# A change to a kernel

A Trainium2 kernel in raw Bass. Each change is traced through the code before it is run; then its result is given, and at the end why.

## The inputs

From the reference program:

~~~python
D_MODEL = 1024
BATCH = 1
SEQ = 512
DEPTH = 1
DEC_BATCH = 1
DEC_SEQ = 32
PAST_LEN = 128
CHUNK = 64
WINDOW = 128
WIN_CHUNKS = WINDOW // CHUNK
BAND = (WIN_CHUNKS + 1) * CHUNK
D_MIX = D_MODEL
HEAD_DIM = 64
N_HEADS = 8
N_KV_HEADS = 2
GQA_GROUP = N_HEADS // N_KV_HEADS
D_ATTN = N_HEADS * HEAD_DIM
D_KV = N_KV_HEADS * HEAD_DIM
D_CONV = D_MIX - D_ATTN
CONV_WIDTH = 3
D_FF = 2816
D_PLE = 256
RMS_EPS = 1e-6
ATTN_SCALE = HEAD_DIM ** -0.5
Q_END = D_ATTN
K_END = Q_END + D_KV
V_END = K_END + D_KV
B_END = V_END + D_CONV
C_END = B_END + D_CONV
D_IN = C_END + D_CONV
kernel_name = 'hymba_swa_sink_shortconv_macaron_ple_step'
_drawn_inputs = setup_inputs
def setup_inputs(seed: int = 0) -> dict:
    key = jax.random.key(seed)
    ks = iter(jax.random.split(key, 40))
    nrm = lambda shape, scale=1.0: jax.random.normal(next(ks), shape, jnp.float32) * scale
    gain = lambda dim: 1.0 + nrm((DEPTH, dim), 0.01)
    return {
        'x_prompt': nrm((BATCH, SEQ, D_MODEL)),
        'x_sample': nrm((DEC_BATCH, DEC_SEQ, D_MODEL)),
        'cache_attn_k': nrm((DEPTH, DEC_BATCH, WINDOW, N_KV_HEADS, HEAD_DIM)),
        'cache_attn_v': nrm((DEPTH, DEC_BATCH, WINDOW, N_KV_HEADS, HEAD_DIM)),
        'cache_conv': nrm((DEPTH, DEC_BATCH, CONV_WIDTH - 1, D_CONV)),
        'p_prompt': nrm((DEPTH, BATCH, SEQ, D_PLE)),
        'p_sample': nrm((DEPTH, DEC_BATCH, DEC_SEQ, D_PLE)),
        'norm_ffn1_pre': gain(D_MODEL),
        'w_ffn1_gate_up': nrm((DEPTH, D_MODEL, 2 * D_FF), D_MODEL ** -0.5),
        'w_ffn1_down': nrm((DEPTH, D_FF, D_MODEL), D_FF ** -0.5),
        'norm_ffn1_post': gain(D_MODEL),
        'norm_mix_pre': gain(D_MODEL),
        'w_in': nrm((DEPTH, D_MODEL, D_IN), D_MODEL ** -0.5),
        'conv_w': nrm((DEPTH, CONV_WIDTH, D_CONV), CONV_WIDTH ** -0.5),
        'attn_sinks': nrm((DEPTH, N_HEADS), 0.5),
        'norm_attn_out': gain(D_ATTN),
        'norm_conv_out': gain(D_CONV),
        'w_out': nrm((DEPTH, D_MIX, D_MODEL), D_MIX ** -0.5),
        'norm_mix_post': gain(D_MODEL),
        'norm_ffn2_pre': gain(D_MODEL),
        'w_ffn2_gate_up': nrm((DEPTH, D_MODEL, 2 * D_FF), D_MODEL ** -0.5),
        'w_ffn2_down': nrm((DEPTH, D_FF, D_MODEL), D_FF ** -0.5),
        'norm_ffn2_post': gain(D_MODEL),
        'norm_ple_pre': gain(D_MODEL),
        'w_ple_gate': nrm((DEPTH, D_MODEL, D_MODEL), D_MODEL ** -0.5),
        'w_ple_proj': nrm((DEPTH, D_PLE, D_MODEL), D_PLE ** -0.5),
        'norm_ple_post': gain(D_MODEL),
    }
def setup_inputs(seed=0):
    import zlib
    import numpy as np
    out = dict(_drawn_inputs(seed))
    spreads = {}
    factors = {'norm_ffn1_pre': 5.996,
     'norm_ffn1_post': 8.0,
     'norm_mix_pre': 3.765,
     'attn_sinks': 64.0,
     'norm_attn_out': 198.06,
     'norm_conv_out': 198.196,
     'norm_mix_post': 46.658,
     'norm_ffn2_pre': 197.291,
     'norm_ffn2_post': 200.0,
     'norm_ple_pre': 171.639,
     'norm_ple_post': 200.0,
     'cache_conv': 4.669}
    for name, (base, spread) in spreads.items():
        noise = np.random.default_rng([zlib.crc32(name.encode()), seed]).standard_normal(out[name].shape)
        drawn = base * np.exp(spread * noise) if base else spread * noise
        out[name] = __import__('jax').numpy.asarray(drawn.astype(out[name].dtype))
    for name, factor in factors.items():
        out[name] = (out[name] * factor).astype(out[name].dtype)
    return out
~~~

## The kernel

This version passes the check below. Parts that the changes do not touch are left out, as marked.

~~~python
from contextlib import ExitStack
import concourse.bass as bass
from concourse import mybir
F32 = mybir.dt.float32
F32R = mybir.dt.float32r
ALU = mybir.AluOpType
ACT = mybir.ActivationFunctionType
AX_X = mybir.AxisListType.X
P = 128
SLOTS = 4
MAXK = 11
A, B = 0, 1
def encoder_layer(nc, t):
    SEQ, D = t["x_prompt"].shape[1:]
    DEC = t["x_sample"].shape[1]
    T = SEQ + DEC
    HT = T // 2
    KD = D // P
    FF = t["w_ffn1_down"].shape[1]
    KF = FF // P
    WINDOW = t["cache_attn_k"].shape[2]
    KP = t["p_prompt"].shape[3] // P
    DA = t["norm_attn_out"].shape[1]
    KA = DA // P
    CHUNK, DH = 64, 64
    SCALE = DH ** -0.5
# ... lines 27 to 29 left out
    XT = SEQ // P + 1
# ... lines 31 to 47 left out
    UP_GROUPS, DOWN_GROUPS = KF // 2, KD // 2
# ... lines 49 to 59 left out
    SQ0 = {"start": 0, "down1": 16, "mix": 48, "out": 64, "down2": 96, "ple": 128}
    Y0 = {"down1": 0, "out": 2 * KD, "down2": 4 * KD}
    PAIR0 = {"up1": 0, "up2": 2 * KF, "ple": 4 * KF}
    HALF0 = {"down1": 0, "down2": KD}
    SUM0 = {"start": 0, "down1": 2, "mix": 6, "out": 10, "down2": 14, "ple": 18}
    SUMMED = [8, 16, 30, 38, 40, 48, 52, 56, 60, 64, 76, 84, 88, 96, 110, 118, 120, 128, 140, 144]
# ... lines 66 to 70 left out
    with ctx:
        def sb(name, shape, dt=F32):
            return ctx.enter_context(nc.sbuf_tensor(name, shape, dt))
        def sem(name):
            return ctx.enter_context(nc.semaphore(name))
        def overlay(shapes):
            with ExitStack() as o:
                return [o.enter_context(nc.sbuf_tensor(n, s, d)) for n, s, d in shapes]
        r = sb("r", [P, KD, T])
        x_hi = sb("x_hi", [P, KD, T], F32R)
        y_down, = overlay([("y_down", [P, KD, T], F32)])
        x_lo = sb("x_lo", [P, KD, T], F32R)
# ... lines 83 to 86 left out
        ssq = sb("ssq", [P, 2, HT])
# ... lines 88 to 91 left out
        ones = sb("ones", [P, P])
        gT = sb("gT", [P, nrows])
        eps = sb("eps", [P, 1])
        x_tok, g_rows = overlay([("x_tok", [P, XT, D], F32), ("g_rows", [nrows, P], F32)])
        (m_hi, ac, zq, cv, cinp, zk, zv, v_band, probs, probs_t, k_cache, v_cache, k_new, k_own, v_own,
         conv_rows, conv_new, rmix, ssm, sinks, sink, nsink, mx, nm, se, es, rs, den) = overlay([
             ("m_hi", [P, KD, T], F32R),
             ("ac", [P, KD, T], F32),
             ("zq", [P, KA * T], F32), ("cv", [P, KA, T + 2], F32),
             ("cinp", [P, KA, T + 4], F32),
             ("zk", [P, T + WINDOW], F32),
             ("zv", [P, T], F32), ("v_band", [P, NCH, P], F32),
             ("probs", [P, 2, 2, 3 * CHUNK], F32), ("probs_t", [P, 2, 4, P], F32),
             ("k_cache", [P, P], F32), ("v_cache", [P, P], F32), ("k_new", [P, P], F32),
             ("k_own", [DEC, P], F32), ("v_own", [DEC, P], F32),
             ("conv_rows", [P, 2, 2, KA], F32), ("conv_new", [4 * KA, P], F32),
             ("rmix", [P, 2, HT], F32), ("ssm", [P, 4, HT], F32),
             ("sinks", [P, 8], F32), ("sink", [P, 3, 2], F32), ("nsink", [P, 3, 2], F32),
             ("mx", [P, 2, 2], F32), ("nm", [P, 2, 2], F32), ("se", [P, 2, 2], F32),
# ... lines 111 to 119 stand in the diff
        misc = ctx.enter_context(nc.psum_tensor("misc", [P, 4, 512], F32))
        bO, bS, bT = misc[:, 1, :], misc[:, 2, :], misc[:, 3, :]
        w_loaded = [sem(f"w_loaded{s}") for s in range(SLOTS)]
        hi_made, lo_made, half_used = sem("hi_made"), sem("lo_made"), sem("half_used")
        unit_done = sem("unit_done")
        x_in = [sem(f"x_in{i}") for i in range(XT)]
        g_in, cache_in, sink_in, p_in = sem("g_in"), sem("cache_in"), sem("sink_in"), sem("p_in")
        consts, turned_g, g_made = sem("consts"), sem("turned_g"), sem("g_made")
        x_turned, r_loaded = sem("x_turned"), sem("r_loaded")
        y_scaled, r_ready, x_hi_made, x_ready = sem("y_scaled"), sem("r_ready"), sem("x_hi_made"), sem("x_ready")
        squared, summed, sum_done = sem("squared"), sem("summed"), sem("sum_done")
        rooted, inverted = sem("rooted"), sem("inverted")
        g_scaled, gate_act, u_scaled = sem("g_scaled"), sem("gate_act"), sem("u_scaled")
        h_made, h_hi_made = sem("h_made"), sem("h_hi_made")
        h_ready = [sem("h_readyA"), sem("h_readyB")]
        y_ready = sem("y_ready")
        z_ready, z_part, conv_step = sem("z_ready"), sem("z_part"), sem("conv_step")
        rows_made, padded, sinks_made = sem("rows_made"), sem("padded"), sem("sinks_made")
        turned_v, band_ready, conv_turned, conv_out = sem("turned_v"), sem("band_ready"), sem("conv_turned"), sem("conv_out")
        scored, max_made, neg_max, sink_arg = sem("scored"), sem("max_made"), sem("neg_max"), sem("sink_arg")
        exp_made, den_made, den_inv, probs_ready = sem("exp_made"), sem("den_made"), sem("den_inv"), sem("probs_ready")
# ... lines 141 to 147 stand in the diff
            c = TASKS[d][0]
            return WINDOW + DEC if c == "sample" else min(c + 1, 3) * CHUNK
        def segments(d):
            c = TASKS[d][0]
            if c == "sample":
                return [(0, WINDOW, 0, v_cache[:]), (WINDOW, DEC, 1, v_own[:])]
            if c == 0:
                return [(0, CHUNK, 1, v_band[0:CHUNK, 0])]
# ... lines 156 to 164 left out
        def chunk_loads(c):
            s, j, slot = stage_of[c], c - C0[stage_of[c]], raw[:, c % SLOTS]
            cols = slice(j * P, j * P + P)
# ... lines 168 to 177 left out
            if s == "out":
                return [(slot[e * DH:(e + 1) * DH, 0:KA, :],
                         w_out[e * DA // 2:(e + 1) * DA // 2, cols].rearrange("(k p) n -> p k n", p=DH))
                        for e in range(2)] + \
                       [(slot[:, KA:KD, :], w_out[DA:D, cols].rearrange("(k p) n -> p k n", p=P))]
            return [(slot[:, 0:KD, :], w_gate[:, cols].rearrange("(k p) n -> p k n", p=P)),
                    (slot[:, KD:KD + KP, :], w_proj[:, cols].rearrange("(k p) n -> p k n", p=P))]
        def used(c):
# ... lines 186 to 191 left out
            if s == "ple":
                return unit_done, U0[s] + 4 * PLE_UNITS.index((j // 2, B)) + 2 + j % 2 + 1, 8
# ... lines 194 to 196 left out
        def psum(n):
            return bank[:, n % 4, 0:HT]
        def half(tile, k, h):
            return tile[:, k, h * HT:(h + 1) * HT]
        def gain(name, k):
            return gT[:, COL[name] + k:COL[name] + k + 1]
        def p_parts(dst, n):
            if n == KP:
# ... lines 205 to 215 stand in the diff
            return 0 if SUM0["mix"] <= n < SUM0["out"] else sum_half(n)
        def sum_bank(n):
            return misc[:, sum_place(n), 0:HT]
        block = ctx.enter_context(nc.Block())
        @block.sync
        def _(sp):
            def load_up(s, i):
                for j in range(4):
                    c = C0[s] + j
                    if isinstance(i, int):
                        if c + 4 * i >= SLOTS:
                            sp.wait_ge(lo_made, c + 4 * i - SLOTS + 1)
                    else:
                        sp.wait_ge(lo_made, i * 4 + (c - SLOTS + 1))
                    sp.dma_start(raw[:, c % SLOTS, 0:KD, :], up[s][j % 2, i * 2 + j // 2])\
                        .then_inc(w_loaded[c % SLOTS], 16)
            def load_down(s, i):
                for j in range(4):
                    c = C0[s] + j
                    sp.wait_ge(lo_made, i * 4 + (c - SLOTS + 1))
                    sp.dma_start(raw[:, c % SLOTS], down[s][i * 2 + j // 2, j % 2])\
                        .then_inc(w_loaded[c % SLOTS], 16)
            def load_short(cs):
                for c in cs:
                    sp.wait_ge(lo_made, c - SLOTS + 1)
                    for dst, src in chunk_loads(c):
                        sp.dma_start(dst, src).then_inc(w_loaded[c % SLOTS], 16)
            for i in range(XT - 1):
                sp.dma_start(x_tok[:, i, :], t["x_prompt"][0, i * P:(i + 1) * P, :]).then_inc(x_in[i], 16)
            sp.dma_start(x_tok[0:DEC, XT - 1, :], t["x_sample"][0]).then_inc(x_in[XT - 1], 16)
            for s, d in (("up1", "down1"), ("up2", "down2")):
                load_up(s, 0)
                with sp.Fori(1, UP_GROUPS) as i:
                    load_up(s, i)
                with sp.Fori(0, DOWN_GROUPS) as i:
                    load_down(d, i)
                if s == "up1":
                    load_short(range(C0["mix"], C0["up2"]))
            load_short(range(C0["ple"], C0["ple"] + SLOTS))
            sp.wait_ge(unit_done, U0["ple"] - 2)
            sp.dma_start(p_tok[:, 0:XT - 1, 0:KP * P], t["p_prompt"][0, 0].rearrange("(i p) n -> p i n", p=P))\
# ... lines 257 to 270 stand in the diff
            nc.gpsimd.memset(eps[:], EPS).then_inc(consts, 1)
            nc.gpsimd.memset(ident[:], 0.0).then_inc(consts, 1)
            pool.wait_ge(consts, 3)
            nc.gpsimd.affine_select(out=ident[:], in_=ident[:], compare_op=ALU.not_equal, fill=1.0, base=0,
                                    pattern=[[-1, P]], channel_multiplier=1).then_inc(consts, 1)
            def add(s, dst, first, i=0, per=0):
                pool.wait_ge(squared, i * per + (s + 1))
                if first:
                    nc.gpsimd.tensor_copy(dst, sq[:, s % 2, :]).then_inc(summed, 1)
                else:
                    pool.wait_ge(summed, i * per + s)
                    nc.gpsimd.tensor_tensor(dst, dst, sq[:, s % 2, :], ALU.add).then_inc(summed, 1)
            def run(s, h, n, fresh):
                for k in range(n):
                    add(s + k, ssq[:, h, :], fresh and k == 0)
            def groups(s0, per_half, n_groups):
                run(s0, A, per_half, True)
                run(s0 + per_half, B, per_half, True)
                if n_groups > 3:
                    with pool.Fori(1, n_groups - 1) as i:
                        for j in range(2 * per_half):
                            add(s0 + j, ssq[:, j // per_half, :], False, i, 2 * per_half)
                last = s0 + 2 * per_half * (n_groups - 1)
                return last
            def last_group(s, per_half):
                for h in (A, B):
# ... lines 297 to 299 left out
            run(SQ0["start"], A, KD, True)
            run(SQ0["start"] + KD, B, KD, True)
# ... lines 302 to 316 left out
        def _(act):
            def split_hi(c, i=0):
# ... lines 319 to 323 left out
                nc.scalar.activation(w_hi[:, s, 0:n, :], raw[:, s, 0:n, :], ACT.Copy).then_inc(hi_made, 1)
            def square(src, s, i=0, per=0):
                if s >= 2:
                    act.wait_ge(summed, i * per + (s - 1))
                return nc.scalar.activation(sq[:, s % 2, :], src, ACT.Square)
            def root(n, size):
                act.wait_ge(sum_done, n + 1)
                nc.scalar.activation(sum_bank(n), sum_bank(n), ACT.Sqrt, bias=eps[:], scale=1.0 / size)\
                    .then_inc(rooted, 1)
            def chain(ci, h, s, after={}):
# ... lines 334 to 336 left out
                for k in range(KD):
                    if post is None:
                        act.wait_ge(r_loaded, k + 1 if h == A else KD + 1)
                    else:
                        act.wait_ge(r_ready, 16 * (ci - 1) + 8 * h + k + 1)
                    nc.scalar.activation(half(x_hi, k, h), half(r, k, h), ACT.Copy, scale=gain(pre, k))\
                        .then_inc(x_hi_made, 1)
                    square(half(r, k, h), s + k).then_inc(squared, 1)
                    if k in after:
                        after[k]()
            def up_gate(s, h, j, i):
                act.wait_ge(g_scaled, i * 4 + (PAIR0[s] + 2 * h + j + 1))
                nc.scalar.activation(tG[:, j, :], tG[:, j, :], ACT.Silu).then_inc(gate_act, 1)
            def up_hi(s, h, j, i):
                p0 = PAIR0[s] + 2 * h + j
                act.wait_ge(h_made, i * 4 + (p0 + 1))
                nc.scalar.activation(half(h_hi, i * 2 + j, h), tU[:, j, :], ACT.Copy).then_inc(h_hi_made, 1)
            def evacuate(u, y_tile, s, i=0):
                act.wait_ge(unit_done, i * 4 + (u + 1))
                square(psum(u), s, i, 4).then_inc(squared, 1)
                nc.scalar.activation(y_tile, psum(u), ACT.Copy).then_inc(y_ready, 1)
# ... lines 358 to 392 left out
            def up_stage(s, ci, s_b, n_pre):
# ... lines 394 to 404 left out
                last = UP_GROUPS - 1
                group(g0 + 4 * last, lambda h, j: up_pair(s, h, j, last))
            def down_stage(s, ci):
                g0, s0, n0, last = C0[s], SQ0[s], SUM0[s], DOWN_GROUPS - 1
# ... lines 409 to 423 left out
            for at, n, src in gain_rows:
                act.dma_start(g_rows[at:at + n, :], src).then_inc(g_in, 16)
# ... lines 426 to 448 left out
            def softmax_exp(d):
                b, n = d % 2, task_keys(d)
                act.wait_ge(neg_max, d + 1)
                for g in range(2):
                    nc.scalar.activation(probs[:, b, g, 0:n], bS[:, g * 192:g * 192 + n], ACT.Exp,
                                         bias=nm[:, b, g:g + 1], scale=SCALE, accum_out=rs[:, b, g:g + 1])
# ... lines 455 to 464 left out
            def mix_squares(n):
                kind, h = n % 2, n // 2
                for k in range(KA):
# ... lines 468 to 471 left out
                    square(half(ac, kind * KA + k, h), SQ0["mix"] + n * KA + k).then_inc(squared, 1)
            def mix_his(n):
                kind, h = n % 2, n // 2
                for k in range(KA):
                    act.wait_ge(m_scaled, n * KA + k + 1)
                    nc.scalar.activation(half(m_hi, kind * KA + k, h), half(ac, kind * KA + k, h), ACT.Copy,
                                         scale=gain("norm_conv_out" if kind else "norm_attn_out", k))\
# ... lines 479 to 486 left out
            nc.scalar.activation(v_band[:, 0:4, :], bS.rearrange("p (m c) -> p m c", m=4), ACT.Copy).then_inc(band_ready, 1)
            act.wait_ge(turned_v, 2)
            nc.scalar.activation(v_band[:, 4:7, :], bT[:, 0:3 * P].rearrange("p (m c) -> p m c", m=3), ACT.Copy)
            nc.scalar.activation(v_band[0:CHUNK, 7, :], bT[0:CHUNK, 3 * P:4 * P], ACT.Copy).then_inc(band_ready, 1)
# ... lines 491 to 494 left out
            nc.scalar.activation(k_own[:], bS[0:DEC, 3 * P:4 * P], ACT.Copy).then_inc(band_ready, 1)
# ... lines 496 to 499 left out
            act.dma_start(t["new_k_sample"].rearrange(flat)[WINDOW - DEC:WINDOW, :], k_own[:]).then_inc(state_stored, 16)
            act.dma_start(t["new_v_sample"].rearrange(flat)[WINDOW - DEC:WINDOW, :], v_own[:]).then_inc(state_stored, 16)
# ... lines 502 to 527 left out
            nc.scalar.activation(conv_new[:], bT[0:4 * KA, 0:P], ACT.Copy).then_inc(conv_out, 1)
# ... lines 529 to 535 left out
            def out_evacuate(i, h, j):
                for m in (2 * j, 2 * j + 1):
                    evacuate(U0["out"] + 8 * i + 4 * h + m, half(y_out, 4 * i + m, h),
                             SQ0["out"] + 8 * i + (4 + KD * i) * h + m)
            group(C0["out"], lambda h, j: out_evacuate(0, h, j))
            last_group(C0["out"] + 4, lambda h, j: out_evacuate(1, h, j), 2, SQ0["out"] + 12, SUM0["out"], False)
            act.wait_ge(state_stored, 16 * 8)
            up_stage("up2", 2, SQ0["down2"] - KD, SUM0["out"] + 3)
            down_stage("down2", 3)
            def ple_gate(g):
                for m in range(2):
                    act.wait_ge(g_scaled, 4 * KF + 2 * g + m + 1)
                    nc.scalar.activation(tG[:, m, :], tG[:, m, :], ACT.Sigmoid).then_inc(gate_act, 1)
            def ple_square(g):
# ... lines 550 to 579 stand in the diff
            def split_lo(c, i=0):
                n, s = width_of[c], c % SLOTS
                dve.wait_ge(hi_made, i * 4 + (c + 1))
                nc.vector.tensor_tensor(w_lo[:, s, 0:n, :], raw[:, s, 0:n, :], w_hi[:, s, 0:n, :].bitcast(F32),
                                        ALU.subtract).then_inc(lo_made, 1)
            def invert(n, dst):
                dve.wait_ge(rooted, n + 1)
                nc.vector.reciprocal(dst, sum_bank(n)).then_inc(inverted, 1)
                dve.wait_ge(inverted, n + 1)
            def chain_r(ci, h, y, n, after={}):
                post, e0 = CHAIN[ci][0], 16 * (ci - 1) + 8 * h
                def scale(k):
                    nc.vector.tensor_tensor(half(y, k, h), sum_bank(n), half(y, k, h), ALU.mult).then_inc(y_scaled, 1)
                invert(n, sum_bank(n))
                scale(0)
                for k in range(KD):
                    if k + 1 < KD:
                        scale(k + 1)
                    dve.wait_ge(y_scaled, e0 + k + 1)
                    nc.vector.scalar_tensor_tensor(half(r, k, h), half(y, k, h), gain(post, k), half(r, k, h),
                                                   ALU.mult, ALU.add).then_inc(r_ready, 1)
                    if k in after:
                        after[k]()
            def chain_lo(ci, h, ks=range(KD)):
                for k in ks:
                    dve.wait_ge(x_hi_made, 16 * ci + 8 * h + k + 1)
                    nc.vector.scalar_tensor_tensor(half(x_lo, k, h), half(r, k, h), gain(CHAIN[ci][1], k),
                                                   half(x_hi, k, h).bitcast(F32), ALU.mult, ALU.subtract)\
                        .then_inc(x_ready, 1)
            def up_scale(s, h, j, i):
                u = U0[s] + 4 * h + 2 * j
                dve.wait_ge(unit_done, i * 8 + (u + 1))
                nc.vector.tensor_tensor(tG[:, j, :], psum(u), rpre[:, h, :], ALU.mult).then_inc(g_scaled, 1)
                dve.wait_ge(unit_done, i * 8 + (u + 2))
                nc.vector.tensor_tensor(tU[:, j, :], psum(u + 1), rpre[:, h, :], ALU.mult).then_inc(u_scaled, 1)
            def up_hidden(s, h, j, i):
# ... lines 616 to 618 left out
                nc.vector.tensor_tensor(tU[:, j, :], tG[:, j, :], tU[:, j, :], ALU.mult).then_inc(h_made, 1)
# ... lines 620 to 635 left out
            def up_stage(s, ci, y, n_pre):
                g0, last = C0[s], UP_GROUPS - 1
# ... lines 638 to 651 left out
            def p_lo(n):
# ... lines 653 to 655 left out
                i.then_inc(p_ready, 1)
# ... lines 657 to 674 left out
            def down_stage(s, ci):
                g0, last = C0[s], DOWN_GROUPS - 1
# ... lines 677 to 681 left out
            nc.vector.tensor_copy(gT[:], bank[:, 0, 0:nrows]).then_inc(g_made, 1)
            dve.wait_ge(g_made, 1)
            for n in ("norm_ffn1_post", "norm_ffn2_post"):
                g = gT[:, COL[n]:COL[n] + KD]
                nc.vector.tensor_scalar(g, g, 0.5, None, ALU.mult).then_inc(g_made, 1)
            for k in range(KD):
                dve.wait_ge(x_turned, k + 1)
                nc.vector.tensor_copy(r[:, k, 0:SEQ], misc[:, k % 3, :]).then_inc(r_loaded, 1)
# ... lines 690 to 701 left out
            def evacuate(v):
# ... lines 703 to 705 left out
                ps, scale = psum(u), rpre[:, h, :]
                if kind == "v":
                    nc.vector.tensor_tensor(zv[:, h * HT:(h + 1) * HT], ps, scale, ALU.mult).then_inc(z_ready, 1)
                    return
                if kind == "q":
                    q_prompt = zq[:, 0:KA * SEQ].rearrange("p (c k n) -> p k c n", k=KA, n=CHUNK)[:, j]
                    q_sample = zq[:, KA * SEQ:KA * T].rearrange("p (k n) -> p k n", k=KA)[:, j]
                    whole, rest = divmod(HT, CHUNK)
# ... lines 714 to 719 left out
                    for a, b, dst in pieces:
                        src, by = ps[:, a:b], scale[:, a:b]
                        if len(dst.shape) == 3:
                            src, by = (z.rearrange("p (c n) -> p c n", n=CHUNK) for z in (src, by))
# ... lines 724 to 727 left out
                if kind in "xb":
                    tmp = (tG if kind == "x" else tU)[:, count["part"] % 2, :]
                    nc.vector.tensor_tensor(tmp, ps, scale, ALU.mult).then_inc(z_part, 1)
                    count["part"] += 1
                    dve.wait_ge(z_part, count["part"])
# ... lines 733 to 736 left out
                for n, (a, b) in enumerate(ranges):
# ... lines 738 to 745 left out
                    if kind == "x":
                        dst = cinp[:, j, token + pad:token + pad + b - a]
                        i = nc.vector.tensor_tensor(dst, dst, tmp[:, a:b], ALU.mult)
                    if kind == "b":
                        src = cv[:, j, token + pad - 2:token + pad - 2 + b - a]
                        i = nc.vector.tensor_tensor(ac[:, KA + j, token:token + b - a], src, tmp[:, a:b], ALU.mult)
                i.then_inc(z_ready, 1)
                if kind == "x":
# ... lines 754 to 757 left out
                    dst = cv[:, j, a:a + n]
                    for tap in range(3):
                        src, w = cinp[:, j, a + tap:a + tap + n], gain("conv_w", tap * KA + j)
# ... lines 761 to 768 left out
            def softmax_max(d):
# ... lines 770 to 777 left out
                nc.vector.tensor_tensor(se[:, b, :], sink[:, p, :], nm[:, b, :], ALU.add).then_inc(sink_arg, 1)
            def softmax_scale(d):
                b, n = d % 2, task_keys(d)
                dve.wait_ge(exp_made, d + 1)
                nc.vector.tensor_tensor(den[:, b, :], rs[:, b, :], es[:, b, :], ALU.add).then_inc(den_made, 1)
                dve.wait_ge(den_made, d + 1)
                nc.vector.reciprocal(den[:, b, :], den[:, b, :]).then_inc(den_inv, 1)
# ... lines 785 to 789 left out
            def attention_out(d):
                c, p = TASKS[d]
                dve.wait_ge(pv_done, d + 1)
                if c == "sample":
                    dst = ac[:, 0:KA, SEQ:T]
                else:
                    dst = ac[:, 2 * p:2 * p + 2, c * CHUNK:(c + 1) * CHUNK]
                nc.vector.tensor_copy(dst, bO[:, 0:P].rearrange("p (t n) -> p t n", n=dst.shape[2]))\
                    .then_inc(attn_ready, 1)
            def mix_norm(n):
# ... lines 800 to 802 left out
                def scale(k):
                    src = half(ac, kind * KA + k, h)
                    nc.vector.tensor_tensor(src, src, rmix[:, kind, :], ALU.mult).then_inc(m_scaled, 1)
# ... lines 806 to 832 left out
            nc.vector.tensor_scalar(nsink[:], sink[:], -1.0, None, ALU.mult).then_inc(sinks_made, 1)
            dve.wait_ge(sinks_made, 7)
            for v in range(20):
# ... lines 836 to 842 left out
                if v == 15:
                    for s, at in enumerate((SEQ, T + 2)):
# ... lines 845 to 857 left out
            last_group(C0["out"] + 4, 2, y_out, SUM0["out"], False)
            up_stage("up2", 2, y_out, SUM0["out"] + 3)
            down_stage("down2", 3)
            def ple_gate(g):
                dve.wait_ge(h_made, PAIR0["ple"] + 2 * g)
                for m in range(2):
                    u = U0["ple"] + 4 * g + m
                    dve.wait_ge(unit_done, u + 1)
                    nc.vector.tensor_tensor(tG[:, m, :], psum(u), rpre[:, PLE_UNITS[g][1], :], ALU.mult)\
                        .then_inc(g_scaled, 1)
            def ple_mul(g):
                i, h = PLE_UNITS[g]
                for m in range(2):
                    u = U0["ple"] + 4 * g + 2 + m
# ... lines 872 to 877 stand in the diff
            chain_lo(3, B)
            ple_mul(1)
            invert(SUM0["down2"] + 3, rpre[:, B, :])
            for g in range(2, 2 * DOWN_GROUPS):
                ple_gate(g)
                ple_mul(g)
# ... lines 884 to 896 stand in the diff
                n = len(tiles)
                for k, (slot, kk, hi, lo) in enumerate(tiles):
                    if hooks and k in hooks:
                        hooks[k]()
                    wh, wl = w_hi[:, slot, kk, :], w_lo[:, slot, kk, :]
                    nc.tensor.matmul(psum(u), wh, hi, start=(k == 0), stop=False)
                    nc.tensor.matmul(psum(u), wh, lo, start=False, stop=False)
                    mm = nc.tensor.matmul(psum(u), wl, hi, start=False, stop=(k == n - 1))
                    if marks and k in marks:
                        mm.then_inc(marks[k], 1)
                mm.then_inc(unit_done, 1)
            def all_sums(n, size=None):
                pe.wait_ge(summed, SUMMED[n])
                last = [m for m in range(n) if sum_place(m) == sum_place(n)]
                if last:
                    pe.wait_ge(inverted, last[-1] + 1)
                k = n - SUM0["mix"]
                src = ssm[:, k, :] if 0 <= k < 4 else ssq[:, sum_half(n), :]
                nc.tensor.matmul(sum_bank(n), ones[:], src, start=True, stop=True).then_inc(sum_done, 1)
            def hi_pass(pair, x_hi, h, wait, hooks={}):
                for k in range(KD):
# ... lines 918 to 920 left out
                    for u, c, ready in pair:
                        if k == 0:
                            ready()
                        for w in (w_hi, w_lo):
                            nc.tensor.matmul(psum(u), w[:, c % SLOTS, k, :], half(x_hi, k, h),
                                             start=(k == 0 and w is w_hi), stop=False)
            def lo_pass(u, c, x_lo, h, wait=None):
                for k in range(KD):
                    if wait:
                        wait(k)
                    mm = nc.tensor.matmul(psum(u), w_hi[:, c % SLOTS, k, :], half(x_lo, k, h),
                                          start=False, stop=(k == KD - 1))
                mm.then_inc(unit_done, 1)
# ... lines 934 to 943 left out
            def up_ready(s, i, h, pos):
                if h == A:
                    pe.wait_ge(lo_made, i * 4 + (C0[s] + pos + 1))
                if not (isinstance(i, int) and i == 0 and h == A):
                    pe.wait_ge(g_scaled if pos % 2 == 0 else u_scaled, i * 4 + (PAIR0[s] + 2 * h + pos // 2 - 2 + 1))
# ... lines 949 to 963 left out
            def down_group(s, i, up_s, hooks_b={}):
                for h in (A, B):
                    if isinstance(i, int) and i == 0:
                        pe.wait_ge(h_ready[h], KF * (1 if s == "down1" else 2))
                    for m in range(2):
# ... lines 969 to 977 left out
                        tiles = [((c + k // MAXK) % SLOTS, k % MAXK, half(h_hi, k, h), half(h_lo, k, h))
# ... lines 979 to 981 left out
            def down_stage(s, up_s, hooks_b):
                last = DOWN_GROUPS - 1
# ... lines 984 to 987 left out
            def turn(dst, src, n=P):
                return nc.tensor.transpose(dst, src, ident[0:n, 0:n])
            pe.wait_ge(consts, 4)
            pe.wait_ge(g_in, 16 * 13)
            turn(bank[:, 0, 0:nrows], g_rows[:], nrows).then_inc(turned_g, 1)
            for k in range(KD):
                if k >= 3:
                    pe.wait_ge(r_loaded, k - 2)
                for i in range(XT - 1):
                    if k == 0:
                        pe.wait_ge(x_in[i], 16)
                    tr = turn(misc[:, k % 3, i * P:(i + 1) * P], x_tok[:, i, k * P:(k + 1) * P])
                tr.then_inc(x_turned, 1)
            pe.wait_ge(x_in[XT - 1], 16)
            for k in range(KD):
                tr = turn(bT[:, k * DEC:(k + 1) * DEC], x_tok[0:DEC, XT - 1, k * P:(k + 1) * P], DEC)
            tr.then_inc(x_turned, 1)
# ... lines 1005 to 1007 left out
            def scores(d, g):
# ... lines 1009 to 1019 left out
                mm = nc.tensor.matmul(bS[:, g * 192:g * 192 + task_keys(d)], q, keys, start=True, stop=True)
                mm.then_inc(scored, 1)
            def turn_probs(d):
# ... lines 1023 to 1025 left out
                for first, rows, place, _ in segments(d):
                    for g in range(2):
                        at = (2 * place + g) * P
                        tr = turn(bT[0:rows, at:at + P], probs[:, d % 2, g, first:first + rows])
                tr.then_inc(turned_p, 1)
            def weigh(d):
# ... lines 1032 to 1035 left out
                for g in range(2):
                    for n, (_, rows, place, values) in enumerate(segs):
                        mm = nc.tensor.matmul(bO[g * DH:(g + 1) * DH, 0:P], values[:, g * DH:(g + 1) * DH],
                                              probs_t[0:rows, d % 2, 2 * place + g, :],
                                              start=(n == 0), stop=(n == len(segs) - 1))
                mm.then_inc(pv_done, 1)
            def turn_kv(part):
                if part == 0:
                    pe.wait_ge(z_ready, 8)
                    for m in range(4):
                        tr = turn(bS[:, m * P:(m + 1) * P], zv[:, m * CHUNK:m * CHUNK + P])
                    tr.then_inc(turned_v, 1)
                    for m in range(4, 7):
                        tr = turn(bT[:, (m - 4) * P:(m - 3) * P], zv[:, m * CHUNK:m * CHUNK + P])
                    turn(bT[0:CHUNK, 3 * P:4 * P], zv[:, 7 * CHUNK:SEQ]).then_inc(turned_v, 1)
                else:
# ... lines 1052 to 1056 left out
                    turn(bS[0:DEC, 3 * P:4 * P], zk[:, SEQ + WINDOW:SEQ + WINDOW + DEC]).then_inc(turned_v, 1)
# ... lines 1058 to 1071 left out
            for v, (tile, h) in list(enumerate(MIX_UNITS))[8:]:
# ... lines 1073 to 1089 left out
                if d == 18:
# ... lines 1091 to 1093 left out
                    turn(bT[0:4 * KA, 0:P], conv_rows[:].rearrange("p s r k -> p (s r k)")).then_inc(conv_turned, 1)
# ... lines 1095 to 1102 left out
            for v in range(2 * KD):
                i, h, pos = v // 8, v % 8 // 4, v % 4
                if i == 0 and pos == 0:
                    units = [(U0["out"] + w, C0["out"] + w % 4, lambda w=w: out_ready(w)) for w in range(v, v + 4)]
                    hooks = {2: lambda: all_sums(SUM0["mix"] + 2), 5: lambda: all_sums(SUM0["mix"] + 3)} if h == A else {}
                    hi_pass(units[0:2], m_hi, h, lambda k: pe.wait_ge(m_hi_made, 8 * h + k + 1), hooks)
                    hi_pass(units[2:4], m_hi, h, lambda k: None)
                    for n, (u, c, _) in enumerate(units):
                        lo_pass(u, c, m_lo, h, None if n else lambda k: pe.wait_ge(m_ready, 8 * h + k + 1))
                if i:
                    out_ready(v)
                    slot = (C0["out"] + 4 + pos) % SLOTS
                    product(U0["out"] + v, [(slot, k, half(m_hi, k, h), half(m_lo, k, h)) for k in range(KD)],
                            {6: lambda: all_sums(n1)} if v == 12 else None)
            up_stage("up2", 2, {2: lambda: all_sums(n1 + 1), 5: lambda: all_sums(n1 + 2)}, {}, n1 + 3)
            def turn_p(part):
                pe.wait_ge(p_in, 32)
                if part < KP:
                    for i in range(XT - 1):
                        tr = turn(misc[:, 2 + part, i * P:(i + 1) * P], p_tok[:, i, part * P:(part + 1) * P])
                    tr.then_inc(p_turned, 1)
                    return
                pe.wait_ge(p_ready, 1)
                for k in range(KP):
                    tr = turn(misc[:, 2, k * DEC:(k + 1) * DEC], p_tok[0:DEC, XT - 1, k * P:(k + 1) * P], DEC)
                tr.then_inc(p_turned, 1)
            n2 = SUM0["down2"]
            down_stage("down2", "up2", {0: {5: lambda: all_sums(n2), 20: lambda: (turn_p(0), turn_p(1))},
                                        1: {13: lambda: turn_p(2), 17: lambda: all_sums(n2 + 1)}})
            def ple_ready(v):
                g, pos = divmod(v, 4)
                i, h = PLE_UNITS[g]
                if h == A and pos < 2:
                    pe.wait_ge(lo_made, C0["ple"] + 2 * i + pos + 1)
                if v < 4:
# ... lines 1138 to 1143 stand in the diff
                    hi_pass(gates, x_hi, h, lambda k: pe.wait_ge(x_hi_made, 48 + 8 * h + k + 1),
                            {4: lambda: all_sums(n2 + 2)} if h == A else {2: lambda: all_sums(n2 + 3)})
                    for n, (u, c, _) in enumerate(gates):
                        lo_pass(u, c, x_lo, h, None if n else lambda k: pe.wait_ge(x_ready, 48 + 8 * h + k + 1))
                else:
# ... lines 1149 to 1177 stand in the diff
        "norm_mix_post", "norm_ffn2_pre", "w_ffn2_gate_up", "w_ffn2_down", "norm_ffn2_post",
        "norm_ple_pre", "w_ple_gate", "w_ple_proj", "norm_ple_post"]
def kernel(**inputs):
    import numpy as np
    import concourse.bacc as bacc
    from concourse.bass_utils import run_bass_kernel_spmd
    nc = bacc.Bacc("TRN2", target_bir_lowering=False, num_devices=1, dynamic_dma_scratch_size=1024)
    arrays, tensors = {}, {}
# ... lines 1186 to 1190 left out
    outs = [("y_prompt", inputs["x_prompt"].shape), ("y_sample", inputs["x_sample"].shape),
# ... lines 1192 to 1198 left out
~~~

## The check

Each version is built for the chip and then run in the instruction-level simulator with its race detector on. The run must end, and the outputs must be finite and agree with the reference within bounds. A version can fail by a data race, a semaphore race, a deadlock, NaN or inf, wrong values, a read of memory that it has not written, or a refusal by the build. The simulator fills memory that was never written with NaN and refuses most reads of bytes that still belong to an earlier tile.

## Change 1, to the kernel above

~~~diff
--- before.py
+++ after.py
@@ -111,9 +111,10 @@
              ("es", [P, 2, 2], F32), ("rs", [P, 2, 2], F32), ("den", [P, 2, 2], F32)])
         _, m_lo, y_out = overlay([("pad_m_hi", [P, KD, T], F32), ("m_lo", [P, KD, T], F32R),
                                   ("y_out", [P, KD, T], F32)])
-        pT_hi, pT_lo, y_ple, p_tok, out_tok = overlay([
+        pT_hi, pT_lo, y_ple, p_tok, out_tok, y_gain, rms_tok, rstd_tok = overlay([
             ("pT_hi", [P, 2 * KP, T], F32R), ("pT_lo", [P, 2 * KP, T], F32R), ("y_ple", [P, KD, T], F32),
-            ("p_tok", [P, XT, T], F32), ("out_tok", [P, XT, D], F32)])
+            ("p_tok", [P, XT, T], F32), ("out_tok", [P, XT, D], F32), ("y_gain", [P, KD, T], F32),
+            ("rms_tok", [P, XT + 1], F32), ("rstd_tok", [P, XT], F32)])
         h_hi = sb("h_hi", [P, KF, T], F32R)
         h_lo = sb("h_lo", [P, KF, T], F32R)
         bank = ctx.enter_context(nc.psum_tensor("bank", [P, 4, 512], F32))
@@ -141,7 +142,8 @@
         turned_p, probs_turned, pv_done, attn_ready = sem("turned_p"), sem("probs_turned"), sem("pv_done"), sem("attn_ready")
         m_scaled, m_hi_made, m_ready = sem("m_scaled"), sem("m_hi_made"), sem("m_ready")
         p_turned, p_hi_made, p_ready = sem("p_turned"), sem("p_hi_made"), sem("p_ready")
-        o_turned, o_by_act, o_by_dve = sem("o_turned"), sem("o_by_act"), sem("o_by_dve")
+        y_gained, r_turned, r_tok_made = sem("y_gained"), sem("r_turned"), sem("r_tok_made")
+        y_turned, tok_rooted, tok_inverted, out_made = sem("y_turned"), sem("tok_rooted"), sem("tok_inverted"), sem("out_made")
         stored, state_stored = sem("stored"), sem("state_stored")
         MIX_UNITS = [(m, h) for g in range(0, len(MIX), 4) for h in (A, B) for m in MIX[g:g + 4]]
         def task_keys(d):
@@ -205,11 +207,11 @@
                 src = misc[:, 2, 0:KP * DEC].rearrange("p (k n) -> p k n", k=KP)
                 return [(dst[:].rearrange("p (k h) t -> p h k t", h=2)[:, B, :, TB:HT], src)]
             return [(dst[:, 2 * n, 0:HT], misc[:, 2 + n, 0:HT]), (dst[:, 2 * n + 1, 0:TB], misc[:, 2 + n, HT:SEQ])]
+        def token_tile(tt):
+            return P if tt < XT - 1 else DEC
         def out_banks(tt):
-            return (misc[:, 2:4], bank[:, 0:2], bank[:, 2:4], misc[:, 2:4], bank[:, 0:2])[tt]
-        def out_part(tt, part):
-            n = P if tt < XT - 1 else DEC
-            return out_tok[0:n, tt, part * D // 2:(part + 1) * D // 2], out_banks(tt)[0:n, part, :]
+            return (misc[:, 0:2], misc[:, 2:4], misc[:, 0:2], misc[:, 2:4], bank[:, 0:2])[tt]
+        TOKEN_SUMS = [((0, 1), misc[:, 3]), ((2, 3, 4), bank[:, 3])]
         def sum_half(n):
             return n if n < 2 else n % 2 if n >= SUM0["ple"] else (n - 2) // 2 % 2
         def sum_place(n):
@@ -257,14 +259,13 @@
                 .then_inc(p_in, 16)
             sp.dma_start(p_tok[0:DEC, XT - 1, 0:KP * P], t["p_sample"][0, 0]).then_inc(p_in, 16)
             load_short(range(C0["ple"] + SLOTS, NCHUNK))
-            for i in range(XT):
-                n = P if i < XT - 1 else DEC
-                sp.wait_ge(o_by_act, 2 * i + 2 if i < 2 else i + 3)
-                if i >= 2:
-                    sp.wait_ge(o_by_dve, i - 1)
-                dst = t["y_prompt"][0, i * P:(i + 1) * P, :] if i < XT - 1 else t["y_sample"][0]
-                sp.dma_start(dst, out_tok[0:n, i, :]).then_inc(stored, 16)
-            sp.wait_ge(stored, 16 * XT)
+            for tt in range(XT):
+                dst = t["y_prompt"][0, tt * P:(tt + 1) * P, :] if tt < XT - 1 else t["y_sample"][0]
+                for part in range(2):
+                    cols = slice(part * D // 2, (part + 1) * D // 2)
+                    sp.wait_ge(out_made, 2 * tt + part + 1)
+                    sp.dma_start(dst[:, cols], out_tok[0:token_tile(tt), tt, cols]).then_inc(stored, 16)
+            sp.wait_ge(stored, 16 * 2 * XT)
         @block.gpsimd
         def _(pool):
             nc.gpsimd.memset(ones[:], 1.0).then_inc(consts, 1)
@@ -550,30 +551,44 @@
                 i, h = PLE_UNITS[g]
                 for m in range(2):
                     act.wait_ge(h_made, 4 * KF + 2 * g + m + 1)
-                    square(half(y_ple, 2 * i + m, h), SQ0["ple"] + 2 * g + m).then_inc(squared, 1)
+                    y = half(y_ple, 2 * i + m, h)
+                    square(y, SQ0["ple"] + 2 * g + m).then_inc(squared, 1)
+                    nc.scalar.activation(half(y_gain, 2 * i + m, h), y, ACT.Copy, scale=gain("norm_ple_post", 2 * i + m))\
+                        .then_inc(y_gained, 1)
+            def copy_r(tt):
+                n = token_tile(tt)
+                act.wait_ge(r_turned, tt + 1)
+                nc.scalar.activation(out_tok[0:n, tt, :].rearrange("p (b c) -> p b c", b=2), misc[0:n, 2:4, :], ACT.Copy)\
+                    .then_inc(r_tok_made, 1)
+            def token_roots(k):
+                act.wait_ge(sum_done, SUM0["ple"] + k + 1)
+                tiles, columns = TOKEN_SUMS[k]
+                whole = [tt for tt in tiles if tt < XT - 1]
+                i = nc.scalar.activation(rms_tok[:, whole[0]:whole[-1] + 1], columns[:, 0:len(whole)], ACT.Sqrt,
+                                         bias=eps[:], scale=1.0 / D)
+                if XT - 1 in tiles:
+                    i = nc.scalar.activation(rms_tok[0:DEC, XT - 1:XT], columns[0:DEC, len(whole):len(whole) + 1],
+                                             ACT.Sqrt, bias=eps[0:DEC], scale=1.0 / D)
+                i.then_inc(tok_rooted, 1)
             chain(3, B, SQ0["ple"] - KD, {3: lambda: ple_gate(0)})
             ple_square(0)
             ple_gate(1)
             ple_square(1)
+            copy_r(0)
             root(SUM0["down2"] + 3, D)
             for g in range(2, 2 * DOWN_GROUPS):
                 ple_gate(g)
+                if g == 2 * DOWN_GROUPS - 1:
+                    nc.scalar.activation(rms_tok[:, XT:XT + 1], eps[:], ACT.Sqrt)
                 ple_square(g)
                 if g < 4:
                     for m in range(2):
                         split_hi(C0["ple"] + 2 * g + m)
-                if g == 5:
-                    root(SUM0["ple"], D)
-            def copy_out(tt, parts):
-                for part in parts:
-                    act.wait_ge(o_turned, tt + 1)
-                    dst, src = out_part(tt, part)
-                    nc.scalar.activation(dst, src, ACT.Copy).then_inc(o_by_act, 1)
-            copy_out(0, (0, 1))
-            root(SUM0["ple"] + 1, D)
-            copy_out(1, (0, 1))
-            for tt in range(2, XT):
-                copy_out(tt, (0,))
+                if g <= XT:
+                    copy_r(g - 1)
+                if g == 6:
+                    token_roots(0)
+            token_roots(1)
             act.wait_ge(state_stored, 16 * 8)
         @block.vector
         def _(dve):
@@ -872,6 +887,24 @@
                     dve.wait_ge(gate_act, PAIR0["ple"] + 2 * g + m + 1)
                     dve.wait_ge(unit_done, u + 1)
                     nc.vector.tensor_tensor(half(y_ple, 2 * i + m, h), psum(u), tG[:, m, :], ALU.mult).then_inc(h_made, 1)
+            def token_inverse(k):
+                dve.wait_ge(tok_rooted, k + 1)
+                tiles = TOKEN_SUMS[k][0]
+                whole = [tt for tt in tiles if tt < XT - 1]
+                cols = slice(whole[0], whole[-1] + 1)
+                i = nc.vector.reciprocal(rstd_tok[:, cols], rms_tok[:, cols])
+                if XT - 1 in tiles:
+                    i = nc.vector.reciprocal(rstd_tok[0:DEC, XT - 1:XT], rms_tok[0:DEC, XT - 1:XT])
+                i.then_inc(tok_inverted, 1)
+                dve.wait_ge(tok_inverted, k + 1)
+            def finish(tt):
+                n = token_tile(tt)
+                dve.wait_ge(y_turned, tt + 1)
+                dve.wait_ge(r_tok_made, tt + 1)
+                for part in range(2):
+                    out = out_tok[0:n, tt, part * D // 2:(part + 1) * D // 2]
+                    nc.vector.scalar_tensor_tensor(out, out_banks(tt)[0:n, part, :], rstd_tok[0:n, tt:tt + 1], out,
+                                                   ALU.mult, ALU.add).then_inc(out_made, 1)
             chain_r(3, B, y_down, SUM0["down2"] + 2, {3: lambda: ple_gate(0)})
             ple_mul(0)
             ple_gate(1)
@@ -884,13 +917,12 @@
                 if g < 4:
                     for m in range(2):
                         split_lo(C0["ple"] + 2 * g + m)
-                if g == 5:
-                    chain_r(4, A, y_ple, SUM0["ple"])
-            chain_r(4, B, y_ple, SUM0["ple"] + 1)
+                if g == 6:
+                    token_inverse(0)
+                    finish(0), finish(1)
+            token_inverse(1)
             for tt in range(2, XT):
-                dve.wait_ge(o_turned, tt + 1)
-                dst, src = out_part(tt, 1)
-                nc.vector.tensor_copy(dst, src).then_inc(o_by_dve, 1)
+                finish(tt)
         @block.tensor
         def _(pe):
             def product(u, tiles, hooks=None, marks=None):
@@ -1138,6 +1170,43 @@
                     pe.wait_ge(y_ready, Y0["down2"] + 2 * KD - 3 + v)
                 else:
                     pe.wait_ge(g_scaled if pos < 2 else h_made, PAIR0["ple"] + 2 * (g - 1) + pos % 2 + 1)
+            def turn_r(tt):
+                n = token_tile(tt)
+                if tt == 0:
+                    pe.wait_ge(p_ready, KP + 1)
+                else:
+                    pe.wait_ge(r_tok_made, tt)
+                pe.wait_ge(r_ready, 16 * 3)
+                for k in range(KD):
+                    tr = turn(misc[0:n, 2 + k // 4, k % 4 * P:(k % 4 + 1) * P], r[:, k, tt * P:tt * P + n])
+                tr.then_inc(r_turned, 1)
+            def turn_y(tt, ks):
+                n, last = token_tile(tt), ks[-1] == KD - 1
+                if ks[0] == 0:
+                    if tt == 1:
+                        pe.wait_ge(r_tok_made, XT)
+                        pe.wait_ge(tok_rooted, 1)
+                    if tt in (2, 3):
+                        pe.wait_ge(out_made, 2 * (tt - 1))
+                    if tt == 4:
+                        pe.wait_ge(g_scaled, PAIR0["ple"] + 2 * 2 * DOWN_GROUPS)
+                pe.wait_ge(y_gained, 12 if tt < 2 else 16 if last else 14)
+                for k in ks:
+                    tr = turn(out_banks(tt)[0:n, k // 4, k % 4 * P:(k % 4 + 1) * P], y_gain[:, k, tt * P:tt * P + n])
+                if last:
+                    tr.then_inc(y_turned, 1)
+            def token_sums(k):
+                pe.wait_ge(summed, SUMMED[SUM0["ple"] + k])
+                if k == 0:
+                    pe.wait_ge(r_tok_made, XT)
+                else:
+                    pe.wait_ge(h_made, PAIR0["ple"] + 2 * 2 * DOWN_GROUPS)
+                tiles, columns = TOKEN_SUMS[k]
+                for c, tt in enumerate(tiles):
+                    n = token_tile(tt)
+                    mm = nc.tensor.matmul(columns[0:n, c:c + 1], ssq[:].rearrange("p h t -> p (h t)")[:, tt * P:tt * P + n],
+                                          ones[:, 0:1], start=True, stop=True)
+                mm.then_inc(sum_done, 1)
             for g, (i, h) in enumerate(PLE_UNITS):
                 gates = [(U0["ple"] + 4 * g + m, C0["ple"] + 2 * i + m, lambda v=4 * g + m: ple_ready(v)) for m in range(2)]
                 if i == 0:
@@ -1149,29 +1218,24 @@
                     for m, (u, c, ready) in enumerate(gates):
                         ready()
                         product(u, x_tiles(c % SLOTS, h),
-                                {3: lambda: all_sums(SUM0["ple"])} if g == 6 and m else None)
+                                {6: lambda: token_sums(0)} if g == 6 and m else None)
                 if g == 0:
                     pe.wait_ge(p_ready, KP + 1)
+                if 1 <= g <= XT:
+                    turn_r(g - 1)
+                if g == 6:
+                    turn_y(0, range(KD)), turn_y(1, range(KD))
+                if g == 7:
+                    turn_y(2, range(KD - 2)), turn_y(3, range(KD - 2))
                 for m in range(2):
                     v, c = 4 * g + 2 + m, C0["ple"] + 2 * i + m
                     ple_ready(v)
                     product(U0["ple"] + v, [(c % SLOTS, KD + k, pT_hi[:, 2 * k + h, 0:HT], pT_lo[:, 2 * k + h, 0:HT])
                                             for k in range(KP)])
-            def turn_out(tt):
-                n = P if tt < XT - 1 else DEC
-                pe.wait_ge(r_ready, 56 if tt < 2 else 64)
-                if tt == 3:
-                    pe.wait_ge(o_by_act, 2)
-                if tt == 4:
-                    pe.wait_ge(o_by_act, 4)
-                for k in range(KD):
-                    tr = turn(out_banks(tt)[0:n, k // 4, k % 4 * P:(k % 4 + 1) * P], r[:, k, tt * P:tt * P + n])
-                tr.then_inc(o_turned, 1)
-            pe.wait_ge(h_made, PAIR0["ple"] + 2 * KD)
-            turn_out(0)
-            all_sums(SUM0["ple"] + 1)
-            for tt in range(1, XT):
-                turn_out(tt)
+            turn_y(4, range(KD - 2))
+            for tt in range(2, XT):
+                turn_y(tt, range(KD - 2, KD))
+            token_sums(1)
 _INS = ["x_prompt", "x_sample", "cache_attn_k", "cache_attn_v", "cache_conv", "p_prompt", "p_sample",
         "norm_ffn1_pre", "w_ffn1_gate_up", "w_ffn1_down", "norm_ffn1_post",
         "norm_mix_pre", "w_in", "conv_w", "attn_sinks", "norm_attn_out", "norm_conv_out", "w_out",
~~~

### Trace

**Step 1. Inventory, in diff order.**
- Overlay: adds `y_gain`, `rms_tok`, `rstd_tok` behind `out_tok`.
- Semaphores: removes `o_turned`, `o_by_act`, `o_by_dve`. Adds `y_gained`, `r_turned`, `r_tok_made`, `y_turned`, `tok_rooted`, `tok_inverted`, `out_made`.
- `out_banks` becomes misc 0:2, misc 2:4, misc 0:2, misc 2:4, bank 0:2. `TOKEN_SUMS` names misc bank 3 and bank 3.
- SP: ten half-row stores gated by `out_made`.
- ACT: `ple_square` also writes `y_gain`; adds `copy_r`, `token_roots` and a small Sqrt at g = 7; removes the two final roots and the copies.
- DVE: adds `token_inverse` and `finish`; removes `chain_r(4, ...)`.
- PE: adds `turn_r`, `turn_y`, `token_sums`; removes `turn_out` and the last two `all_sums`.

**Step 2. Numbers.** T = 544, HT = 272, KD = 8, KF = 22, KP = 2, XT = 5, DOWN_GROUPS = 4. `PAIR0["ple"]` = 88 and `SUM0["ple"]` = 18. There are eight ple groups g = 0..7. Group g has gate units `U0+4g`, `U0+4g+1` and projection units `U0+4g+2`, `U0+4g+3`.

**Step 3. Do the new SBUF tiles fit over dead bytes?** The overlay holds 8704 + 8704 + 17408 + 10880 + 20480 + 17408 + 24 + 20 = 83628 bytes. The overlays release their space before `h_hi` and `h_lo` are allocated, 47872 bytes each, 95744 together, so the peak need not grow. `y_gain` is first written after `act.wait_ge(h_made, 4 * KF + 2 * g + m + 1)`, which follows a ple unit's completion. Matmuls complete in program order, as the Trainium skill's TensorE page says, so the down2 reads of h are over by then. `rms_tok` and `rstd_tok` come later still.

**Step 4. `turn_r` and `copy_r`, first trips.** Does `turn_r(0)` at g = 1 overwrite the p transposes in misc 2:4? It waits `p_ready` 3, the count DVE reaches after its last read of them. It also waits `r_ready` 48, which is chain 3 complete for both halves (32 + 8 + 8). ACT runs `ple_square(1)` and then `copy_r(0)`. `ple_square(1)` needs the projections of g = 1, which PE issues straight after `turn_r(0)`, and `turn_r(0)` does not need `copy_r(0)`. No cycle there.

**Step 5. Middle and last `turn_r`.** At g = 3, `turn_r(2)` waits `r_tok_made` 2. That comes from `copy_r(1)`, run by ACT at its g = 2 after `ple_square(2)`, and the projections of g = 2 are already issued on PE. At g = 5, `turn_r(4)` waits `r_tok_made` 4 from `copy_r(3)` at ACT g = 4, also already fed. Then `copy_r(4)` at ACT g = 5 brings `r_tok_made` to 5. Each wait looks back one group, which is sound.

**Step 6. `token_sums(0)` in the second gate product of g = 6.** It waits `SUMMED[18]` = 140, which is 128 + 12 squares, groups 0..5. ACT issues those squares without anything from g = 6. It also waits `r_tok_made` 5, reachable by step 5. The matmuls give [128, 1] outputs in misc bank 3, a different bank from the open product, so its accumulation bits are untouched. `sum_done` becomes 19, the value `token_roots(0)` waits for. PE then finishes the gates and `unit_done` stands at U0 + 26.

**Step 7. `turn_y(0)` at g = 6.** It waits `y_gained` 12, supplied by ACT through `ple_square(5)`. The h_made count for group 5 is 88 + 12 = 100, which needs only projections already issued. Misc banks 0:2 were last read by DVE for the chain and `invert(SUM0["down2"] + 3, ...)`, earlier on DVE than those h_made increments. This transpose runs.

**Step 8. `turn_y(1)` at g = 6.** With `tt == 1` and `ks[0] == 0`, PE executes `pe.wait_ge(r_tok_made, XT)`, met, and then `pe.wait_ge(tok_rooted, 1)`. Who increments `tok_rooted`? Only `i.then_inc(tok_rooted, 1)` in `token_roots`, first called on ACT under `if g == 6: token_roots(0)`. Can ACT get there while PE stands at this wait?

ACT's body for g = 6 is, in order:
- `ple_gate(6)`: waits `g_scaled` 88 + 13 and 88 + 14. DVE supplies both from gate units 24 and 25, which are done.
- `ple_square(6)`: for m = 0 waits `h_made` at 88 + 12 + 0 + 1 = 101.
- only afterwards `token_roots(0)`.

`h_made` is 100 after group 5. The increment to 101 comes from DVE's `ple_mul(6)`, with `u = U0["ple"] + 4 * g + 2 + m` = U0 + 26 and `dve.wait_ge(unit_done, u + 1)`, that is U0 + 27.

Unit U0 + 26 is the first product of the `for m in range(2)` loop, which PE reaches only after `turn_y(0, range(KD)), turn_y(1, range(KD))`. PE issues from one stream and does not pass its own wait.

The loop is therefore closed: PE waits `tok_rooted` 1; ACT waits `h_made` 101; DVE waits `unit_done` U0 + 27; PE has to issue that unit.

**Step 9. Can another increment break the cycle?** In ple, `h_made` comes only from `ple_mul`, and 100 is its exact total through g = 5. The earlier total is 2 * 44 = 88, matching `PAIR0["ple"]`. `unit_done` rises only at the end of a product or `lo_pass`, and transposes in `turn_y` do not touch it. ACT's call to `token_roots(0)` cannot move ahead of `ple_square(6)` in its own stream. The omitted lines of this region do not enter, since every link is a printed line.

**Step 10. The remaining places, briefly.** `finish(0)` and `finish(1)` on DVE sit after `ple_mul(6)` and are never reached. At g = 7, `turn_y(2)` waits `out_made` 2 and `turn_y(3)` waits 4, which DVE would supply at its g = 6. `turn_y(4)` waits `g_scaled` 88 + 16, all gates read. `token_sums(1)` waits `h_made` 104 before using bank 3. The store waits run 1..10 and total 160. No earlier fault appears among these.

**Step 11. Weighing.** The cycle of step 8 depends on no timing: the counts are exact and it arises on every schedule. Nothing before g = 6 appears racy or illegal. The expected failure is a hang in ple group 6, with PE at `tok_rooted`, ACT at `h_made` and DVE at `unit_done`.

Verdict before the run: it deadlocks (chance of passing: 3 in 100).

### Result

The version deadlocked.

~~~text
DeadlockException: Deadlock detected!
simulate(): machine quiescent with 6 timeline(s) still parked — deadlock:
  Core 0: DVE waits for PE, PE waits for ACT, ACT waits for DVE.
  The program has branches, so an instruction said to be still to come may never run.
  Core 0: DVE is stuck at I-3743 (TensorTensor, kernel.py:889): unit_done (Sem107) is 286 and must be >= 287. PE I-8707 (Matmult, kernel.py:936) would add 1, but comes 14 instructions after I-8692, where PE is stuck; 5 more instructions would add to it.
  Core 0: PE is stuck at I-8692 (EventSemaphore, just before kernel.py:1021): tok_rooted (Sem171) is 0 and must be >= 1. ACT I-2194 (Activation, kernel.py:567) would add 1, but comes 7 instructions after I-2186, where ACT is stuck; 1 more instruction would add to it.
  Core 0: ACT is stuck at I-2186 (EventSemaphore, just before kernel.py:329): h_made (Sem134) is 100 and must be >= 101. DVE I-3743 (TensorTensor, kernel.py:889) would add 1, but DVE is stuck at it; 3 more instructions would add to it.
  Core 0: PL is stuck at I-794 (EventSemaphore, just before kernel.py:283): squared (Sem126) is 140 and must be >= 141. ACT I-2187 (Activation, kernel.py:329) would add 1, but comes 1 instruction after I-2186, where ACT is stuck; 3 more instructions would add to it.
  Core 0: SP is stuck at I-347 (DMACopy, kernel.py:267): out_made (Sem173) is 0 and must be >= 1. DVE I-3752 (TensorScalarPtr, kernel.py:906) would add 1, but comes 5 instructions after I-3743, where DVE is stuck; 9 more instructions would add to it.
~~~

## Trying a fix

Step 8 found this fault. The message shows its three waits: PE at tok_rooted 0 of 1, ACT at h_made 100 of 101, DVE at unit_done 286 of 287. The repair can let ACT reach `token_roots(0)` before `ple_square(6)`; it needs only `token_sums(0)`, already issued.

~~~diff
--- before.py
+++ after.py
@@ -579,4 +579,6 @@
             for g in range(2, 2 * DOWN_GROUPS):
                 ple_gate(g)
+                if g == 6:
+                    token_roots(0)
                 if g == 2 * DOWN_GROUPS - 1:
                     nc.scalar.activation(rms_tok[:, XT:XT + 1], eps[:], ACT.Sqrt)
@@ -587,6 +589,4 @@
                 if g <= XT:
                     copy_r(g - 1)
-                if g == 6:
-                    token_roots(0)
             token_roots(1)
             act.wait_ge(state_stored, 16 * 8)
~~~

ACT now runs `token_roots(0)` after `ple_gate(6)`. Its sum_done 19 comes from the second gate product, so tok_rooted rises, `turn_y(1)` passes and PE issues unit U0 + 26 for DVE. No count changes, and misc bank 3 stays guarded. The waits for out_made 2 and 4 at g = 7 follow from DVE's g = 6. The tail, never run so far, may still hide a race or a wrong value, above all where y_gained 12 relies on a left-out unit order, but its printed counts agree. Chance of passing: 85 in 100.

The patched version passed the check.

The run confirms that the cycle of step 8 is gone and that group 7, the closing transposes and the stores end with values in bounds; the patched version was not run on a chip. The patch cures the fault: ACT reaches `token_roots(0)` before it needs group 6's projections. It gives up nothing: PE's wait for `tok_rooted` already puts the projections of group 6, and with them `ple_square(6)`, behind the root. The left-out unit order behind `y_gained` 12 was rightly marked as a risk.

## Why change 1 failed

Each engine runs its own stream in order, and no stream may wait on something that needs its own later instruction. The rule comes from the code; the Trainium skill's hang guide names an unsatisfiable set of semaphore waits as a usual cause of a hang. Before the change, `turn_out` stood after the whole loop over the ple groups, so its waits held back no projection. A chip would hang too; not run.

The trace in hindsight. The forecast before the first run was right, and steps 8 and 9 decided it. Recounted: U0 is 260, from 286 = U0 + 26; 83628 bytes, `SUMMED[18]` = 140, `r_ready` 48, `sum_done` 19, `g_scaled` 101 and 102. These hold. Of the waits in step 10, the failing run reached only SP's first, for `out_made` 1, as the message shows; the patched version has the same lines and completes in the simulator. The DVE reads of misc banks 0:2 in step 7 rest partly on left-out lines, and the deadlock does not depend on them.

To carry over. When a change puts a cross-engine wait into an engine's stream, follow the awaited increment back through the streams of the other engines and check that nothing that has to come before it needs an instruction behind the new wait, as `ple_square(6)` here needed the projections of its own group.
